# A change to a kernel

A Trainium2 kernel in raw Bass. Each change is traced through the code before it is run; then its result is given, and at the end why.

## The inputs

From the reference program:

~~~python
D_MODEL = 1024
BATCH = 1
SEQ = 512
DEPTH = 1
HEAD_DIM = 64
N_MOBA_HEADS = 6
N_FOX_HEADS = 6
CONV_CH = 256
MOBA_W = N_MOBA_HEADS * HEAD_DIM
FOX_W = N_FOX_HEADS * HEAD_DIM
MIX_W = MOBA_W + FOX_W + CONV_CH
SPLIT_SIZES = [MOBA_W, MOBA_W, MOBA_W, FOX_W, FOX_W, FOX_W, N_FOX_HEADS, CONV_CH, CONV_CH, CONV_CH]
IN_W = int(sum(SPLIT_SIZES))
SPLIT_IDX = [int(v) for v in np.cumsum(SPLIT_SIZES)[:-1]]
MOBA_BLOCK = 256
MOBA_TOPK = 3
MOBA_Q_CHUNK = 32
FOX_Q_BLOCK = 128
CONV_WIDTH = 3
REL_BUCKETS = 32
REL_MAX_DIST = 128
D_FF = -(-8 * D_MODEL // (3 * 256)) * 256
RMS_EPS = 1e-6
kernel_name = "hybrid_moba_fox_shortconv_block"
_drawn_inputs = setup_inputs
def setup_inputs(seed: int = 0) -> dict:
    key = jax.random.key(seed)
    ks = jax.random.split(key, 14)
    f32 = jnp.float32
    nrm = lambda k, shape, s: (jax.random.normal(k, shape, f32) * s).astype(f32)
    return {
        "x": nrm(ks[0], (BATCH, SEQ, D_MODEL), 1.0),
        "w_in": nrm(ks[1], (DEPTH, D_MODEL, IN_W), D_MODEL ** -0.5),
        "b_f": 2.0 + nrm(ks[2], (DEPTH, N_FOX_HEADS), 0.1),
        "conv_w": nrm(ks[3], (DEPTH, CONV_WIDTH, CONV_CH), CONV_WIDTH ** -0.5),
        "w_out": nrm(ks[4], (DEPTH, MIX_W, D_MODEL), MIX_W ** -0.5),
        "rel_bias": nrm(ks[5], (REL_BUCKETS, N_MOBA_HEADS), 0.5),
        "g_pre_mix": 1.0 + nrm(ks[6], (DEPTH, D_MODEL), 0.05),
        "g_post_mix": 1.0 + nrm(ks[7], (DEPTH, D_MODEL), 0.05),
        "g_pre_ffn": 1.0 + nrm(ks[8], (DEPTH, D_MODEL), 0.05),
        "g_post_ffn": 1.0 + nrm(ks[9], (DEPTH, D_MODEL), 0.05),
        "w_gate": nrm(ks[10], (DEPTH, D_MODEL, D_FF), D_MODEL ** -0.5),
        "w_up": nrm(ks[11], (DEPTH, D_MODEL, D_FF), D_MODEL ** -0.5),
        "w_down": nrm(ks[12], (DEPTH, D_FF, D_MODEL), D_FF ** -0.5),
    }
def setup_inputs(seed=0):
    import zlib
    import numpy as np
    out = dict(_drawn_inputs(seed))
    spreads = {}
    factors = {'b_f': 18.787}
    for name, (base, spread) in spreads.items():
        noise = np.random.default_rng([zlib.crc32(name.encode()), seed]).standard_normal(out[name].shape)
        drawn = base * np.exp(spread * noise) if base else spread * noise
        out[name] = __import__('jax').numpy.asarray(drawn.astype(out[name].dtype))
    for name, factor in factors.items():
        out[name] = (out[name] * factor).astype(out[name].dtype)
    return out
~~~

## The kernel

This version passes the check below. Parts that the changes do not touch are left out, as marked.

~~~python
from contextlib import ExitStack
import concourse.bass as bass
from concourse import mybir
ALU = mybir.AluOpType
ACT = mybir.ActivationFunctionType
F32 = mybir.dt.float32
F32R = mybir.dt.float32r
BF16 = mybir.dt.bfloat16
P = 128
SEQ = 512
D = 1024
TT = SEQ // P
KT = D // P
DH = 64
N_MOBA = 6
N_FOX = 6
PAIRS = (N_MOBA + N_FOX) // 2
MOBA_PAIRS = N_MOBA // 2
CONV_CH = 256
D_FF = 2816
FT = D_FF // P
MOBA_W = N_MOBA * DH
FOX_W = N_FOX * DH
EPS = 1e-6
SCALE = DH ** -0.5
MASKED = -1.0e30
BUCKETS = 32
REL = 640
U_WOUT = 24
U_GU = U_WOUT + KT
U_DOWN = U_GU + 2 * FT
WOUT_ORDER = [6, 0, 1, 2, 3, 4, 7, 5]
RAW = 4
LOOP_DOWN = 16
LAST = FT - LOOP_DOWN
PROJ = (0, 1)
SBANK = (2, 3)
TBANK = (4, 5)
OBANK = 6
VTBANK = 7
MIX_BANKS = (2, 0, 2, 0)
GU_BANKS = ((6, 7), (2, 3))
DOWN_BANKS = (0, 4, 6, 2)
STEPS = 8 * PAIRS
def group(p, j):
    return j if p == 0 else 4 + 3 * (p - 1) + j
F_GROUP = 3
CONV_GROUP = group(PAIRS, 0)
GROUPS = CONV_GROUP + 6
def unit_group(u):
    return group(u // 3, u % 3)
def has_hi(G):
    return G != F_GROUP and G < CONV_GROUP and (G if G < 3 else G - 4) % 3 != 2
def finished(g):
    if g < 0:
        return []
    p, s = divmod(g, 8)
    if p < PAIRS - 1:
        return [group(p + 1, j) for j in range(3) if (8 * j + 7) // 3 == s]
    if p == PAIRS - 1:
        return [CONV_GROUP + m for m in range(6) if (8 * m + 7) // 6 == s]
    return []
def splits_at(g):
    if g < 0:
        return []
    p, s = divmod(g, 8)
    if p < PAIRS - 1:
        ahead = {0: 3 * p + 5, 4: 3 * p + 6, 5: 3 * p + 7}
    else:
        ahead = dict(zip((0, 1, 2, 3, 4, 6, 7, 8), range(3 * PAIRS + 2, U_WOUT + 4)))
        s = g - 8 * (PAIRS - 1)
    return [ahead[s]] if s in ahead else []
def hybrid_block(nc, x, w_in_units, w_f, b_f, conv_w, w_out, rel_bias, bucket_onehot, g_pre_mix, g_post_mix,
                 g_pre_ffn, g_post_ffn, w_gate_units, w_up_units, w_down, out):
    rel_rows = nc.dram_tensor("rel_rows", (N_MOBA, REL), F32, kind="Internal")
    cum_rows = nc.dram_tensor("cum_rows", (N_FOX, SEQ), F32, kind="Internal")
    with ExitStack() as ctx:
        def sem(name):
            return ctx.enter_context(nc.semaphore(name))
        base = (nc.sbuf_base + 63) // 64 * 64
        KB = 1024
        def at(name, offset, shape, dt=F32):
            return nc.alloc_sbuf_tensor_at(name, shape, dt, offset=base + offset)
        o = 0
        x_sb = at("x_sb", o, [P, TT, D]); o += 16 * KB
# ... lines 86 to 88 left out
        lact_hi = at("lact_hi", o + 8 * KB, [P, LAST, SEQ], F32R)
        lact_lo = at("lact_lo", o + 20 * KB, [P, LAST, SEQ], F32R); o += 32 * KB
# ... lines 91 to 93 left out
        last_hi = [at(f"last_hi{n}", last_at[n], [P, KT, P], F32R) for n in range(4)]
        last_lo = [at(f"last_lo{n}", last_at[n] + 4 * KB, [P, KT, P], F32R) for n in range(4)]
# ... lines 96 to 99 left out
        w_hi = [at(f"w_hi{n}", o + 8 * KB * n, [P, KT, P], F32R) for n in range(4)]
        w_lo = [at(f"w_lo{n}", o + 8 * KB * n + 4 * KB, [P, KT, P], F32R) for n in range(4)]; o += 32 * KB
# ... lines 102 to 112 left out
        q_hl, q_lh, k_hl = [None] * 2, [None] * 2, [None] * 2
# ... lines 114 to 123 left out
        bias = at("bias", a + 62 * KB, [P, 2, 2, SEQ])
        ext_hi = [at(f"ext_hi{n}", a + 8 * KB * n, [P, KT, P], F32R) for n in range(4)]
        ext_lo = [at(f"ext_lo{n}", a + 8 * KB * n + 4 * KB, [P, KT, P], F32R) for n in range(4)]
# ... lines 127 to 137 left out
        g_post_ffn_b = at("g_post_ffn_b", a + 64 * KB, [P, D])
        ff_y = at("ff_y", a, [P, TT, D])
        ff_sq = at("ff_sq", a + 16 * KB, [P, D])
# ... lines 141 to 147 left out
        wf_hi = at("wf_hi", o, [P, KT, N_FOX], F32R); o += 192
        wf_lo = at("wf_lo", o, [P, KT, N_FOX], F32R); o += 192
        eps = at("eps", o, [P, 1]); o += 32
        bf_c = at("bf_c", o, [N_FOX, 1]); o += 32
        relb = at("relb", o, [BUCKETS + 1, N_MOBA]); o += 32
        sumsq = at("sumsq", o, [P, 4, TT]); o += 64
        std = at("std", o, [P, 4, TT]); o += 64
        rstd = at("rstd", o, [P, 4, TT]); o += 64
        neg_max = at("neg_max", o, [P, STEPS]); o += 192
        row_sum = at("row_sum", o, [P, STEPS]); o += 192
        row_inv = at("row_inv", o, [P, STEPS]); o += 192
        assert base + o <= nc.sbuf_usable_end, (base + o, nc.sbuf_usable_end)
        onehot = at("onehot", a + 62 * KB, [BUCKETS + 1, REL])
        rel_row = at("rel_row", a + 65 * KB, [N_MOBA, REL])
# ... lines 162 to 166 left out
        bank = ctx.enter_context(nc.psum_tensor("bank", [P, 8, SEQ], F32))
# ... lines 168 to 173 left out
        rel_out = sem("rel_out")
# ... lines 175 to 177 left out
        out_done = sem("out_done")
        consts_done = sem("consts_done")
        after_set = sem("after_set")
        rel_done = sem("rel_done")
        rel_copied = sem("rel_copied")
        sq_done = sem("sq_done")
        std_done = sem("std_done")
# ... lines 185 to 190 left out
        lo_done = sem("lo_done")
        wf_hi_done = sem("wf_hi_done")
        wf_lo_done = sem("wf_lo_done")
        proj_done = sem("proj_done")
        proj_hi = sem("proj_hi")
        proj_read = sem("proj_read")
        swapped = sem("swapped")
        vT_done = sem("vT_done")
        v_hi_done = sem("v_hi_done")
        v_lo_done = sem("v_lo_done")
        f_z_done = sem("f_z_done")
        f_log_done = sem("f_log_done")
        f_cum_done = sem("f_cum_done")
# ... lines 204 to 211 left out
        pv_done = sem("pv_done")
# ... lines 213 to 216 left out
        conv_lo = sem("conv_lo")
        mix_unit_used = sem("mix_unit_used")
# ... lines 219 to 227 left out
        silu_done = sem("silu_done")
        act_done = sem("act_done")
        act_hi_done = sem("act_hi_done")
        act_lo_done = sem("act_lo_done")
        down_done = sem("down_done")
        down_tile = sem("down_tile")
        ff_normed = sem("ff_normed")
        y_done = sem("y_done")
        SQ1, SQ2, SQ3, SQ4 = range(4)
        def norm_no(n, t):
            return {SQ1: t + 1, SQ2: TT + 2 * t + 1, SQ3: TT + 2 * t + 2, SQ4: 3 * TT + t + 1}[n]
        def split_slot(u):
            if U_WOUT + 4 <= u < U_GU:
                return ext_hi[u - U_WOUT - 4], ext_lo[u - U_WOUT - 4]
            if U_GU <= u < U_GU + 2:
                return fst_hi[u - U_GU], fst_lo[u - U_GU]
            if u >= U_DOWN + LOOP_DOWN:
                return last_hi[u - U_DOWN - LOOP_DOWN], last_lo[u - U_DOWN - LOOP_DOWN]
            return w_hi[u % 4], w_lo[u % 4]
        block = ctx.enter_context(nc.Block())
        @block.sync
        def _(sp):
            def load(u, src, free_value=None):
                if free_value is not None:
                    sp.wait_ge(lo_done, free_value)
                sp.dma_start(raw[u % RAW][:, :, :], src).then_inc(raw_in[u % RAW], 16)
            def unit(w, n):
                return w[n].rearrange("p (k n) -> p k n", n=P)
            def rows(w, k):
                return w[P * k:P * (k + 1), :].rearrange("p (k n) -> p k n", n=P)
            for t in range(TT):
                sp.dma_start(x_sb[:, t, :], x[P * t:P * (t + 1), :]).then_inc(x_in[t], 16)
            load(0, unit(w_in_units, 0))
            sp.dma_start(g_mix_c[:, :], g_pre_mix).then_inc(small_in, 16)
            sp.dma_start(bf_c[:, :], b_f).then_inc(small_in, 16)
            sp.dma_start(conv_w_c[:, :, :], conv_w).then_inc(small_in, 16)
            load(1, unit(w_in_units, 1))
            load(2, unit(w_in_units, 2))
            sp.dma_start(relb[0:BUCKETS, :], rel_bias).then_inc(tables_in, 16)
            sp.dma_start(onehot[:, :], bucket_onehot).then_inc(tables_in, 16)
            sp.dma_start(wf_raw[:, :, :], w_f).then_inc(wf_in, 16)
            for u in range(3, U_WOUT):
                load(u, unit(w_in_units, u), u - RAW + 1 if u >= RAW else None)
            for n, k in enumerate(WOUT_ORDER):
                load(U_WOUT + n, rows(w_out, k), U_WOUT + n - RAW + 1)
            with sp.Fori(0, FT // 2) as i:
                for j in range(4):
                    w = (w_gate_units, w_up_units)[j % 2]
                    load(U_GU + j, w[bass.ds(i * 2 + j // 2, 1)].rearrange("o p (k n) -> (o p) k n", n=P),
                         i * 4 + (U_GU + j - RAW + 1))
            with sp.Fori(0, LOOP_DOWN // 4) as i:
                for j in range(4):
                    load(U_DOWN + j, w_down[bass.ds(i * (4 * P) + P * j, P), :].rearrange("p (k n) -> p k n", n=P),
                         i * 4 + (U_DOWN + j - RAW + 1))
            for f in range(LOOP_DOWN, FT):
                load(U_DOWN + f, rows(w_down, f), U_DOWN + f - RAW + 1)
            for t in range(TT):
                sp.wait_ge(y_done, t + 1)
                sp.dma_start(out[P * t:P * (t + 1), :], ff_y[:, t, :]).then_inc(out_done, 16)
            sp.wait_ge(out_done, 16 * TT)
        @block.gpsimd
        def _(pool):
            nc.gpsimd.memset(eps[:, :], EPS).then_inc(consts_done, 1)
            nc.gpsimd.memset(ident[:, :], 1.0).then_inc(consts_done, 1)
            nc.gpsimd.memset(ident_b[:, :], 1.0).then_inc(consts_done, 1)
            nc.gpsimd.memset(mask_b[:, :], 0.0).then_inc(consts_done, 1)
            pool.wait_ge(consts_done, 4)
            for m in (ident, ident_b):
                nc.gpsimd.affine_select(out=m[:, :], in_=m[:, :], compare_op=ALU.is_equal, fill=0.0, base=0,
                                        pattern=[[-1, P]], channel_multiplier=1).then_inc(consts_done, 1)
            nc.gpsimd.affine_select(out=mask_b[:, :], in_=mask_b[:, :], compare_op=ALU.is_ge, fill=MASKED, base=0,
                                    pattern=[[-1, P]], channel_multiplier=1).then_inc(consts_done, 1)
            nc.gpsimd.memset(f_one[:, :], 1.0).then_inc(consts_done, 1)
            pool.wait_ge(sq_done, TT)
            for m in (v_hi[0], v_lo[0], v_hi[1], v_lo[1]):
                nc.gpsimd.memset(m[:, :, 1, :].bitcast(F32), 0.0).then_inc(consts_done, 1)
            pool.wait_ge(rel_copied, 2)
            pool.dma_start(rel_rows.ap(), rel_row[:, :]).then_inc(rel_out, 16)
            for p in range(PAIRS):
                s = p % 2
                if p == 0:
                    pool.wait_ge(rel_out, 16)
                if p == MOBA_PAIRS:
                    pool.wait_ge(cum_out, 16)
                if p >= 2:
                    pool.wait_ge(biased, 8 * (p - 1))
                for h in range(2):
                    if p < MOBA_PAIRS:
                        src = bass.AP(rel_rows, (2 * p + h) * REL, [[1, P], [1, SEQ]])
                    else:
                        src = bass.AP(cum_rows, (2 * (p - MOBA_PAIRS) + h) * SEQ, [[0, P], [1, SEQ]])
                    pool.dma_start(bias[:, s, h, :], src).then_inc(bias_in[s], 16)
                pool.wait_ge(proj_read, group(p, 0) + 1)
                if p == 0:
                    pool.wait_ge(consts_done, 12)
                for n in range(4):
                    h, to = divmod(n, 2)
                    if 4 * p + n:
                        pool.wait_ge(swapped, 4 * p + n)
                    nc.gpsimd.tensor_copy(q_lh[s][DH * to:DH * (to + 1), h, :],
                                          q_hl[s][DH - DH * to:P - DH * to, h, :]).then_inc(swapped, 1)
                if p == 0:
                    pool.wait_ge(f_cum_done, 1)
                    pool.dma_start(cum_rows.ap(), f_cum[:, :]).then_inc(cum_out, 16)
            pool.wait_ge(pv_done, 2 * PAIRS)
            pool.wait_ge(biased, STEPS)
            pool.dma_start(g_post_mix_b[:, :], g_post_mix.partition_broadcast(P)).then_inc(g_mix_in, 16)
            pool.dma_start(g_pre_ffn_b[:, :], g_pre_ffn.partition_broadcast(P)).then_inc(g_mix_in, 16)
            pool.wait_ge(sq_done, 3 * TT)
            pool.dma_start(g_post_ffn_b[:, :], g_post_ffn.partition_broadcast(P)).then_inc(g_ffn_in, 16)
        @block.scalar
        def _(act_e):
            def split(u, value=None):
                hi, _ = split_slot(u)
                v = u if value is None else value
                act_e.wait_ge(raw_in[u % RAW], 16 * (v // RAW + 1) if value is None else value)
                nc.scalar.copy(hi[:, :, :], raw[u % RAW][:, :, :]).then_inc(hi_done, 1)
            def sum_squares(n, t, src, junk):
                nc.scalar.activation(junk, src, ACT.Square, accum_out=sumsq[:, n, t:t + 1]).then_inc(sq_done, 1)
                act_e.wait_ge(sq_done, norm_no(n, t))
                nc.scalar.activation(std[:, n, t:t + 1], sumsq[:, n, t:t + 1], ACT.Sqrt, bias=eps[:, :],
                                     scale=1.0 / D).then_inc(std_done, 1)
# ... lines 350 to 379 left out
            def evac_v(p):
                act_e.wait_ge(vT_done, p + 1)
                if p >= 2:
                    act_e.wait_ge(pv_done, 2 * (p - 1))
                nc.scalar.copy(v_hi[p % 2][:, :, 0:3:2, :],
                               bank[:, VTBANK, :].rearrange("p (j h d) -> p j h d", j=TT, h=2)).then_inc(v_hi_done, 1)
            def evac_pT(g):
                i = g % 4
                act_e.wait_ge(t_done, g + 1)
                if g >= 4:
                    act_e.wait_ge(pv_done, g // 4)
                nc.scalar.copy(pT_hi[:, 0:i + 1, P * i:P * (i + 1)],
                               bank[:, TBANK[g % 2], 0:P * (i + 1)].rearrange("p (j q) -> p j q", q=P)
                               ).then_inc(pT_hi_done, 1)
            def evac_o(p):
                act_e.wait_ge(pv_done, 2 * p + 2)
                nc.scalar.copy(cat_hi[:, p, :], bank[:, OBANK, :]).then_inc(o_hi, 1)
            def forget_log():
                act_e.wait_ge(f_z_done, 2)
                nc.scalar.activation(f_abs[:, :], f_abs[:, :], ACT.Exp, scale=-1.0).then_inc(f_log_done, 1)
                act_e.wait_ge(f_log_done, 1)
                nc.scalar.activation(f_log[:, :], f_abs[:, :], ACT.Ln, bias=1.0).then_inc(f_log_done, 1)
# ... lines 402 to 406 left out
            for g in range(STEPS + 2):
# ... lines 408 to 411 left out
                        act_e.wait_ge(t_done, g - 1)
                    n = P * (g % 4 + 1)
                    nc.scalar.activation(probs[:, g % 2, 0:n], logits[:, g % 2, 0:n], ACT.Exp, scale=-1.0,
                                         bias=neg_max[:, g:g + 1], accum_out=row_sum[:, g:g + 1]
                                         ).then_inc(exp_done, 1)
                for u in splits_at(g):
                    if 4 <= u:
                        act_e.wait_ge(proj_done, unit_group(u - 4) + 1)
                    split(u)
                if g >= 1:
                    for G in finished(g - 1):
                        evac_hi(G)
                if p < PAIRS and s == 2:
                    evac_v(p)
# ... lines 426 to 429 left out
                if g >= 9 and (g - 9) % 8 == 1:
                    evac_o((g - 9) // 8)
                if g - 8 * (PAIRS - 1) in conv_hi_at:
                    c = conv_hi_at[g - 8 * (PAIRS - 1)]
                    act_e.wait_ge(proj_read, CONV_GROUP + 3 * c + 3)
                    nc.scalar.copy(cat_hi[:, 6 + c, :], conv_o[:, :]).then_inc(conv_hi, 1)
            act_e.wait_ge(pv_done, 2 * PAIRS - 2)
            split(U_WOUT + 4)
            act_e.wait_ge(t_done, STEPS)
            split(U_WOUT + 5)
            evac_o(PAIRS - 1)
            split(U_WOUT + 6)
            split(U_WOUT + 7)
            split(U_GU)
            split(U_GU + 1)
            def evac_h2(t):
                for b in range(2):
                    act_e.wait_ge(h2T_done, 2 * t + b + 1)
                    nc.scalar.copy(hn_hi[:, 4 * b:4 * b + 4, P * t:P * (t + 1)],
                                   bank[:, TBANK[b], :].rearrange("p (k q) -> p k q", q=P)).then_inc(h2_hi, 1)
            for t in range(TT):
                if t == TT - 1:
                    for n in range(2):
                        act_e.wait_ge(mix_unit_used, 3 + n)
                        split(U_GU + 2 + n)
                if t >= 1:
                    evac_h2(t - 1)
                act_e.wait_ge(mix_done, t + 1)
                b = MIX_BANKS[t]
                sum_squares(SQ2, t, bank[:, b:b + 2, :].rearrange("p a n -> p (a n)"), mix_sq[:, :])
# ... lines 460 to 462 left out
            def silu(f, par):
                act_e.wait_ge(gate_done, f + 1)
                if isinstance(f, int) and f == 0:
                    act_e.wait_ge(up_done, 1)
                if not isinstance(f, int) or f >= 2:
                    act_e.wait_ge(act_done, f - 1)
                nc.scalar.activation(silu_g[:, par, :], bank[:, GU_BANKS[par][0], :], ACT.Silu).then_inc(silu_done, 1)
            def split_gu(f, par):
                act_e.wait_ge(up_done, f + 1)
                for n in range(2):
                    u = U_GU + 4 + 2 * par + n
                    split(u, f * 8 + (16 * (u // RAW + 1) - 8 * par))
            def act_split(f, n):
                dst = act_hi[:, n, :] if n < 2 else lact_hi[:, n - 2, :]
                nc.scalar.copy(dst, act[:, f, :]).then_inc(act_hi_done, 1)
# ... lines 478 to 488 left out
            def down_turn(i, j):
                act_e.wait_ge(down_done, i * 4 + (j + 1))
                split(U_DOWN + 4 + j, i * 16 + 16 * ((U_DOWN + 4) // RAW + 1))
                if isinstance(i, int):
                    act_split(4 * i + j + 2, j % 2)
                else:
                    nc.scalar.copy(act_hi[:, j % 2, :], act[:, bass.ds(i * 4 + (j + 2), 1), :].rearrange(
                        "p o n -> p (o n)")).then_inc(act_hi_done, 1)
# ... lines 497 to 502 left out
                act_split(f + 2, n)
                split(U_DOWN + LOOP_DOWN + n)
            for n in range(LAST):
                act_split(LOOP_DOWN + n, 2 + n)
                if n + 2 < LAST:
                    split(U_DOWN + LOOP_DOWN + n + 2)
            for t in range(TT):
                act_e.wait_ge(down_tile, t + 1)
                b = DOWN_BANKS[t]
                sum_squares(SQ4, t, bank[:, b:b + 2, :].rearrange("p a n -> p (a n)"), ff_sq[:, :])
        @block.vector
        def _(dve):
            def split(u, value=None):
                hi, lo = split_slot(u)
                dve.wait_ge(hi_done, u + 1 if value is None else value)
                nc.vector.tensor_tensor(lo[:, :, :], raw[u % RAW][:, :, :], hi[:, :, :],
                                        ALU.subtract).then_inc(lo_done, 1)
            def inverse_std(n, t):
                dve.wait_ge(std_done, norm_no(n, t))
                nc.vector.reciprocal(rstd[:, n, t:t + 1], std[:, n, t:t + 1]).then_inc(rstd_done, 1)
                dve.wait_ge(rstd_done, norm_no(n, t))
            nc.vector.memset(relb[BUCKETS:BUCKETS + 1, :], MASKED).then_inc(after_set, 1)
# ... lines 525 to 588 left out
            def forget_z():
                dve.wait_ge(proj_done, F_GROUP + 1)
                nc.vector.tensor_scalar(f_z[:, :], bank[0:N_FOX, PROJ[F_GROUP % 2], :], bf_c[:, :], None, ALU.add
                                        ).then_inc(proj_read, 1)
                dve.wait_ge(proj_read, F_GROUP + 1)
                nc.vector.tensor_scalar(f_abs[:, :], f_z[:, :], -1.0, None, ALU.mult).then_inc(f_z_done, 1)
                dve.wait_ge(f_z_done, 1)
                nc.vector.tensor_tensor(f_abs[:, :], f_z[:, :], f_abs[:, :], ALU.max).then_inc(f_z_done, 1)
            def forget_cum():
                dve.wait_ge(f_log_done, 2)
                nc.vector.scalar_tensor_tensor(out=f_z[:, :], in0=f_z[:, :], scalar=0.0, in1=f_log[:, :],
                                               op0=ALU.min, op1=ALU.subtract).then_inc(f_z_done, 1)
                dve.wait_ge(f_z_done, 3)
                dve.wait_ge(consts_done, 8)
                nc.vector.tensor_tensor_scan(f_cum[:, :], f_one[:, :], f_z[:, :], 0.0, ALU.mult,
                                             ALU.subtract).then_inc(f_cum_done, 1)
            def evac_v(p):
                dve.wait_ge(v_hi_done, p + 1)
                nc.vector.tensor_tensor(v_lo[p % 2][:, :, 0:3:2, :],
                                        bank[:, VTBANK, :].rearrange("p (j h d) -> p j h d", j=TT, h=2),
                                        v_hi[p % 2][:, :, 0:3:2, :], ALU.subtract).then_inc(v_lo_done, 1)
            def evac_pT(g):
                i = g % 4
                dve.wait_ge(pT_hi_done, g + 1)
                nc.vector.tensor_tensor(pT_lo[:, 0:i + 1, P * i:P * (i + 1)],
                                        bank[:, TBANK[g % 2], 0:P * (i + 1)].rearrange("p (j q) -> p j q", q=P),
                                        pT_hi[:, 0:i + 1, P * i:P * (i + 1)], ALU.subtract).then_inc(pT_lo_done, 1)
            def evac_o(p):
                dve.wait_ge(o_hi, p + 1)
                nc.vector.tensor_tensor(cat_lo[:, p, :], bank[:, OBANK, :], cat_hi[:, p, :], ALU.subtract
                                        ).then_inc(o_lo, 1)
# ... lines 620 to 628 left out
            for g in range(STEPS + 2):
# ... lines 630 to 666 left out
                    evac_o((g - 9) // 8)
                if g - 8 * (PAIRS - 1) in conv_lo_at:
                    c = conv_lo_at[g - 8 * (PAIRS - 1)]
                    dve.wait_ge(conv_hi, c + 1)
                    nc.vector.tensor_tensor(cat_lo[:, 6 + c, :], conv_o[:, :], cat_hi[:, 6 + c, :], ALU.subtract
                                            ).then_inc(conv_lo, 1)
            split(U_WOUT + 4)
            split(U_WOUT + 5)
            evac_o(PAIRS - 1)
            for u in range(U_WOUT + 6, U_GU + 2):
                split(u)
            def evac_h2(t):
                for b in range(2):
                    dve.wait_ge(h2_hi, 2 * t + b + 1)
                    nc.vector.tensor_tensor(hn_lo[:, 4 * b:4 * b + 4, P * t:P * (t + 1)],
                                            bank[:, TBANK[b], :].rearrange("p (k q) -> p k q", q=P),
                                            hn_hi[:, 4 * b:4 * b + 4, P * t:P * (t + 1)], ALU.subtract
                                            ).then_inc(h2_lo, 1)
# ... lines 685 to 707 left out
            def gated(f, par):
                dve.wait_ge(silu_done, f + 1)
                dve.wait_ge(up_done, f + 1)
                dst = act[:, f, :] if isinstance(f, int) else \
                    act[:, bass.ds(f, 1), :].rearrange("p o n -> p (o n)")
                nc.vector.tensor_tensor(dst, bank[:, GU_BANKS[par][1], :], silu_g[:, par, :], ALU.mult
                                        ).then_inc(act_done, 1)
                for n in range(2):
                    split(U_GU + 4 + 2 * par + n, f * 2 + (U_GU + 4 + n + 1))
            def act_split(f, n, count):
                hi = act_hi[:, n, :] if n < 2 else lact_hi[:, n - 2, :]
                lo = act_lo[:, n, :] if n < 2 else lact_lo[:, n - 2, :]
                src = act[:, f, :] if isinstance(f, int) else act[:, bass.ds(f, 1), :].rearrange("p o n -> p (o n)")
                dve.wait_ge(act_hi_done, count)
                nc.vector.tensor_tensor(lo, src, hi, ALU.subtract).then_inc(act_lo_done, 1)
# ... lines 723 to 738 left out
            for n in range(LAST):
                act_split(LOOP_DOWN + n, 2 + n, LOOP_DOWN + n + 1)
                if n + 2 < LAST:
                    split(U_DOWN + LOOP_DOWN + n + 2)
            dve.wait_ge(g_ffn_in, 16)
            dve.wait_ge(act_lo_done, FT)
            for t in range(TT):
                inverse_std(SQ4, t)
                b = DOWN_BANKS[t]
                nc.vector.scalar_tensor_tensor(out=ff_y[:, t, :], in0=bank[:, b:b + 2, :].rearrange("p a n -> p (a n)"),
                                               scalar=rstd[:, SQ4, t:t + 1], in1=g_post_ffn_b[:, :], op0=ALU.mult,
                                               op1=ALU.mult).then_inc(ff_normed, 1)
                dve.wait_ge(ff_normed, t + 1)
                nc.vector.tensor_tensor(ff_y[:, t, :], ff_y[:, t, :], x_sb[:, t, :], ALU.add).then_inc(y_done, 1)
        @block.tensor
        def _(pe):
            def product(out_ap, st, mv, first, last, check=False):
                (sh, sl), (mh, ml) = st, mv
                nc.tensor.matmul(out_ap, sh, mh, start=first, stop=False, skip_group_check=check)
                nc.tensor.matmul(out_ap, sh, ml, start=False, stop=False, skip_group_check=check)
                return nc.tensor.matmul(out_ap, sl, mh, start=False, stop=last, skip_group_check=check)
            pe.wait_ge(consts_done, 5)
            for t in range(TT):
                pe.wait_ge(xn_done, t + 1)
# ... lines 763 to 773 left out
            def proj_step(G, u, k):
                if k == 0:
                    pe.wait_ge(lo_done, u + 1)
                    if G >= 2:
                        pe.wait_ge(proj_read, G - 1)
                hi, lo = w_hi[u % 4], w_lo[u % 4]
                mm = product(bank[:, PROJ[G % 2], :], (hi[:, k, :], lo[:, k, :]), (hn_hi[:, k, :], hn_lo[:, k, :]),
                             k == 0, k == KT - 1)
                if k == KT - 1:
                    mm.then_inc(proj_done, 1)
            def relative_rows():
                pe.wait_ge(tables_in, 32)
                pe.wait_ge(after_set, 1)
                nc.tensor.matmul(bank[0:N_MOBA, OBANK, :], relb[:, :], onehot[:, 0:SEQ], start=True, stop=True)
                nc.tensor.matmul(bank[0:N_MOBA, VTBANK, 0:REL - SEQ], relb[:, :], onehot[:, SEQ:REL], start=True,
                                 stop=True).then_inc(rel_done, 1)
# ... lines 790 to 799 left out
            for k in range(KT):
                mm = product(bank[0:P, PROJ[F_GROUP % 2], :][0:N_FOX], (wf_hi[:, k, :], wf_lo[:, k, :]),
                             (hn_hi[:, k, :], hn_lo[:, k, :]), k == 0, k == KT - 1)
            mm.then_inc(proj_done, 1)
            def logits_step(g):
                p, s = divmod(g, 8)
                h, i = divmod(s, 4)
                n = P * (i + 1)
                if s == 0:
                    pe.wait_ge(proj_read, group(p, 1) + 1)
                    pe.wait_ge(swapped, 4 * p + 4)
                if g >= 2:
                    pe.wait_ge(biased, g - 1)
                b = SBANK[g % 2]
                q = slice(P * i, P * (i + 1))
                k_ap = k_hl[p % 2][:, h, 0:n]
                nc.tensor.matmul(bank[:, b, 0:n], q_hl[p % 2][:, h, q], k_ap, start=True, stop=False,
# ... lines 817 to 824 left out
            def transpose_step(g):
                i = g % 4
                pe.wait_ge(normed, g + 1)
                if g >= 2:
                    pe.wait_ge(pT_lo_done, g - 1)
                for j in range(i + 1):
                    mm = nc.tensor.transpose(bank[:, TBANK[g % 2], P * j:P * (j + 1)],
                                             probs[:, g % 2, P * j:P * (j + 1)], ident[:, :])
                mm.then_inc(t_done, 1)
            def pv(head):
                p, h = divmod(head, 2)
                pe.wait_ge(pT_lo_done, 4 * head + 4)
                pe.wait_ge(v_lo_done, p + 1)
                if h == 0 and p >= 1:
                    pe.wait_ge(o_lo, p)
                for j in range(TT):
                    vh = v_hi[p % 2][:, j, h:h + 2, :].rearrange("p a d -> p (a d)")
                    vl = v_lo[p % 2][:, j, h:h + 2, :].rearrange("p a d -> p (a d)")
                    mm = product(bank[:, OBANK, P * j:SEQ], (vh, vl),
                                 (pT_hi[:, j, P * j:SEQ], pT_lo[:, j, P * j:SEQ]),
                                 h == 0 and j == 0, h == 1 and j == TT - 1, check=True)
                mm.then_inc(pv_done, 1)
            def v_tokens(p):
                pe.wait_ge(proj_read, group(p, 2) + 1)
                if p >= 1:
                    pe.wait_ge(v_lo_done, p)
                for j in range(TT):
                    mm = nc.tensor.transpose(bank[:, VTBANK, P * j:P * (j + 1)], vT[:, P * j:P * (j + 1)],
                                             ident[:, :])
                mm.then_inc(vT_done, 1)
            def mix_part(t, n):
                k = WOUT_ORDER[n]
                if t == 0:
                    pe.wait_ge(lo_done, U_WOUT + n + 1)
                    if k < PAIRS:
                        pe.wait_ge(o_lo, k + 1)
                    else:
                        pe.wait_ge(conv_lo, k - PAIRS + 1)
                hi, lo = split_slot(U_WOUT + n)
                for h in range(2):
                    c = slice(4 * h, 4 * h + 4)
                    mm = product(bank[:, MIX_BANKS[t] + h, :],
                                 (cat_hi[:, k, P * t:P * (t + 1)], cat_lo[:, k, P * t:P * (t + 1)]),
                                 (hi[:, c, :].rearrange("p k n -> p (k n)"), lo[:, c, :].rearrange("p k n -> p (k n)")),
                                 n == 0, n == KT - 1)
                if t == TT - 1 and n < 7:
                    mm.then_inc(mix_unit_used, 1)
                if n == KT - 1:
                    mm.then_inc(mix_done, 1)
# ... lines 874 to 897 left out
            def h2_tokens(t):
                pe.wait_ge(h2_done, t + 1)
                for b in range(2):
                    if t >= 1:
                        pe.wait_ge(h2_lo, 2 * t - 1 + b)
                    else:
                        pe.wait_ge(pT_lo_done, STEPS)
                    for k in range(4 * b, 4 * b + 4):
                        mm = nc.tensor.transpose(bank[:, TBANK[b], P * (k % 4):P * (k % 4 + 1)],
                                                 mix_y[:, t % 2, P * k:P * (k + 1)], ident[:, :])
                    mm.then_inc(h2T_done, 1)
            for t in range(1, TT):
                if t == 1:
                    pe.wait_ge(proj_read, GROUPS)
                else:
                    pe.wait_ge(mix_normed, t - 1)
                for n in range(KT):
                    mix_part(t, n)
                    if n == 5:
                        h2_tokens(t - 1)
            def ff_half(slot, b, tokens):
                for k in range(KT):
                    mm = product(bank[:, b, tokens], (slot[0][:, k, :], slot[1][:, k, :]),
                                 (hn_hi[:, k, tokens], hn_lo[:, k, tokens]), k == 0, k == KT - 1)
                return mm
            pe.wait_ge(lo_done, U_GU + 2)
            pe.wait_ge(h2_lo, 2 * (TT - 1))
            pe.wait_ge(o_lo, PAIRS)
            pe.wait_ge(v_lo_done, PAIRS)
            early, late, every = slice(0, SEQ - P), slice(SEQ - P, SEQ), slice(0, SEQ)
# ... lines 928 to 938 left out
            ff_half(g1, GU_BANKS[1][0], late).then_inc(gate_done, 1)
            pe.wait_ge(lo_done, U_GU + 4)
            ff_half(u1, GU_BANKS[1][1], every).then_inc(up_done, 1)
            with pe.Fori(1, FT // 2) as i:
                for par in range(2):
                    pe.wait_ge(lo_done, i * 4 + (U_GU + 2 * par + 2))
                    pe.wait_ge(act_done, i * 2 + (par - 1))
                    for n, done in enumerate((gate_done, up_done)):
                        s = 2 * par + n
                        ff_half((w_hi[s], w_lo[s]), GU_BANKS[par][n], every).then_inc(done, 1)
            def down(units, acts, t, first, last):
                for h in range(2):
                    c = slice(4 * h, 4 * h + 4)
                    mm = product(bank[:, DOWN_BANKS[t] + h, :],
                                 (acts[0][:, P * t:P * (t + 1)], acts[1][:, P * t:P * (t + 1)]),
                                 (units[0][:, c, :].rearrange("p k n -> p (k n)"),
                                  units[1][:, c, :].rearrange("p k n -> p (k n)")), first, last)
                return mm
            pe.wait_ge(mix_normed, TT)
            def down_turn(j, count, first):
                pe.wait_ge(act_lo_done, count)
                for t in range(TT):
                    if first and t >= 2:
                        pe.wait_ge(act_done, FT - TT + 1 + t)
                    mm = down((w_hi[j], w_lo[j]), (act_hi[:, j % 2, :], act_lo[:, j % 2, :]), t, first, False)
                mm.then_inc(down_done, 1)
            for j in range(4):
                pe.wait_ge(lo_done, U_DOWN + j + 1)
                down_turn(j, j + 1, j == 0)
            with pe.Fori(1, LOOP_DOWN // 4) as i:
                for j in range(4):
                    pe.wait_ge(lo_done, i * 4 + (U_DOWN + j + 1))
                    down_turn(j, i * 4 + (j + 1), False)
            for t in range(TT):
                for n in range(LAST):
                    if t == 0:
                        pe.wait_ge(lo_done, U_DOWN + LOOP_DOWN + n + 1)
                        pe.wait_ge(act_lo_done, LOOP_DOWN + n + 1)
                    mm = down((last_hi[n], last_lo[n]), (lact_hi[:, n, :], lact_lo[:, n, :]), t, False,
                              n == LAST - 1)
                mm.then_inc(down_tile, 1)
def bucket_table():
    import math
    import numpy as np
    dist = np.maximum(np.arange(REL) - (P - 1), 0)
    exact = BUCKETS // 2
    far = np.log(np.maximum(dist, 1).astype(np.float32) / np.float32(exact)) / np.float32(math.log(128 / exact))
    large = np.minimum(exact + (far * np.float32(BUCKETS - exact)).astype(np.int32), BUCKETS - 1)
    bucket = np.where(dist < exact, dist, large)
    bucket = np.where(np.arange(REL) < P - 1, BUCKETS, bucket)
    return (np.arange(BUCKETS + 1)[:, None] == bucket[None, :]).astype(np.float32)
def kernel(x, w_in, b_f, conv_w, w_out, rel_bias, g_pre_mix, g_post_mix, g_pre_ffn, g_post_ffn, w_gate, w_up,
# ... lines 991 to 994 left out
    def units(w):
        w = np.asarray(w)
        n = w.shape[1] // P
        return np.ascontiguousarray(w.reshape(KT, P, n, P).transpose(2, 1, 0, 3).reshape(n, P, KT * P))
# ... lines 999 to 1024 left out
    for name, a in arrays.items():
        a = np.ascontiguousarray(a)
        ins[f"in_{name}"] = a
        args.append(nc.dram_tensor(f"in_{name}", a.shape, mybir.dt.from_np(a.dtype), kind="ExternalInput").ap())
    out = nc.dram_tensor("out", (SEQ, D), F32, kind="ExternalOutput").ap()
# ... lines 1030 to 1033 left out
~~~

## The check

Each version is built for the chip and then run in the instruction-level simulator with its race detector on. The run must end, and the outputs must be finite and agree with the reference within bounds. A version can fail by a data race, a semaphore race, a deadlock, NaN or inf, wrong values, a read of memory that it has not written, or a refusal by the build. The simulator fills memory that was never written with NaN and refuses most reads of bytes that still belong to an earlier tile.

## Change 1, to the kernel above

~~~diff
--- before.py
+++ after.py
@@ -47,8 +47,14 @@
 F_GROUP = 3
 CONV_GROUP = group(PAIRS, 0)
 GROUPS = CONV_GROUP + 6
+WOUT_SLOT = (0, 1, "ext0", 2, 3, "ext1", "ext2", "ext3")
 def unit_group(u):
     return group(u // 3, u % 3)
+def slot_groups(u):
+    if u < U_WOUT:
+        return unit_group(u - 4) + 1
+    slot = WOUT_SLOT[u - U_WOUT]
+    return unit_group(U_WOUT - 4 + slot) + 1 if isinstance(slot, int) else 0
 def has_hi(G):
     return G != F_GROUP and G < CONV_GROUP and (G if G < 3 else G - 4) % 3 != 2
 def finished(g):
@@ -65,11 +71,9 @@
         return []
     p, s = divmod(g, 8)
     if p < PAIRS - 1:
-        ahead = {0: 3 * p + 5, 4: 3 * p + 6, 5: 3 * p + 7}
-    else:
-        ahead = dict(zip((0, 1, 2, 3, 4, 6, 7, 8), range(3 * PAIRS + 2, U_WOUT + 4)))
-        s = g - 8 * (PAIRS - 1)
-    return [ahead[s]] if s in ahead else []
+        return [u for at, u in ((0, 3 * p + 5), (4, 3 * p + 6), (5, 3 * p + 7)) if at == s]
+    s = g - 8 * (PAIRS - 1)
+    return [3 * PAIRS + 2 + n for n, at in enumerate((0, 1, 2, 3, 4, 6, 6, 7, 8)) if at == s]
 def hybrid_block(nc, x, w_in_units, w_f, b_f, conv_w, w_out, rel_bias, bucket_onehot, g_pre_mix, g_post_mix,
                  g_pre_ffn, g_post_ffn, w_gate_units, w_up_units, w_down, out):
     rel_rows = nc.dram_tensor("rel_rows", (N_MOBA, REL), F32, kind="Internal")
@@ -151,6 +155,8 @@
         bf_c = at("bf_c", o, [N_FOX, 1]); o += 32
         relb = at("relb", o, [BUCKETS + 1, N_MOBA]); o += 32
         sumsq = at("sumsq", o, [P, 4, TT]); o += 64
+        half_sum = at("half_sum", o, [P, 2]); o += 32
+        half_eps = at("half_eps", o, [P, 1]); o += 32
         std = at("std", o, [P, 4, TT]); o += 64
         rstd = at("rstd", o, [P, 4, TT]); o += 64
         neg_max = at("neg_max", o, [P, STEPS]); o += 192
@@ -194,7 +200,7 @@
         proj_done = sem("proj_done")
         proj_hi = sem("proj_hi")
         proj_read = sem("proj_read")
-        swapped = sem("swapped")
+        swapped = [sem(f"swapped{n}") for n in range(2)]
         vT_done = sem("vT_done")
         v_hi_done = sem("v_hi_done")
         v_lo_done = sem("v_lo_done")
@@ -231,14 +237,19 @@
         act_lo_done = sem("act_lo_done")
         down_done = sem("down_done")
         down_tile = sem("down_tile")
+        half_eps_done = sem("half_eps_done")
+        half_scaled = sem("half_scaled")
         ff_normed = sem("ff_normed")
         y_done = sem("y_done")
         SQ1, SQ2, SQ3, SQ4 = range(4)
         def norm_no(n, t):
             return {SQ1: t + 1, SQ2: TT + 2 * t + 1, SQ3: TT + 2 * t + 2, SQ4: 3 * TT + t + 1}[n]
         def split_slot(u):
-            if U_WOUT + 4 <= u < U_GU:
-                return ext_hi[u - U_WOUT - 4], ext_lo[u - U_WOUT - 4]
+            if U_WOUT <= u < U_GU:
+                slot = WOUT_SLOT[u - U_WOUT]
+                if isinstance(slot, int):
+                    return w_hi[slot], w_lo[slot]
+                return ext_hi[int(slot[3])], ext_lo[int(slot[3])]
             if U_GU <= u < U_GU + 2:
                 return fst_hi[u - U_GU], fst_lo[u - U_GU]
             if u >= U_DOWN + LOOP_DOWN:
@@ -281,10 +292,14 @@
                          i * 4 + (U_DOWN + j - RAW + 1))
             for f in range(LOOP_DOWN, FT):
                 load(U_DOWN + f, rows(w_down, f), U_DOWN + f - RAW + 1)
-            for t in range(TT):
+            for t in range(TT - 1):
                 sp.wait_ge(y_done, t + 1)
                 sp.dma_start(out[P * t:P * (t + 1), :], ff_y[:, t, :]).then_inc(out_done, 16)
-            sp.wait_ge(out_done, 16 * TT)
+            for h in range(2):
+                sp.wait_ge(y_done, TT + h)
+                sp.dma_start(out[P * (TT - 1):SEQ, SEQ * h:SEQ * (h + 1)], ff_y[:, TT - 1, SEQ * h:SEQ * (h + 1)]
+                             ).then_inc(out_done, 16)
+            sp.wait_ge(out_done, 16 * (TT + 1))
         @block.gpsimd
         def _(pool):
             nc.gpsimd.memset(eps[:, :], EPS).then_inc(consts_done, 1)
@@ -301,9 +316,13 @@
             pool.wait_ge(sq_done, TT)
             for m in (v_hi[0], v_lo[0], v_hi[1], v_lo[1]):
                 nc.gpsimd.memset(m[:, :, 1, :].bitcast(F32), 0.0).then_inc(consts_done, 1)
-            pool.wait_ge(rel_copied, 2)
-            pool.dma_start(rel_rows.ap(), rel_row[:, :]).then_inc(rel_out, 16)
-            for p in range(PAIRS):
+            def swap(p):
+                s = p % 2
+                pool.wait_ge(proj_hi, 2 * p + 1)
+                pool.dma_start(q_lh[s][DH:P, :, :], q_hl[s][0:DH, :, :]).then_inc(swapped[s], 16)
+                pool.wait_ge(proj_read, group(p, 0) + 1)
+                pool.dma_start(q_lh[s][0:DH, :, :], q_hl[s][DH:P, :, :]).then_inc(swapped[s], 16)
+            def load_bias(p):
                 s = p % 2
                 if p == 0:
                     pool.wait_ge(rel_out, 16)
@@ -317,16 +336,14 @@
                     else:
                         src = bass.AP(cum_rows, (2 * (p - MOBA_PAIRS) + h) * SEQ, [[0, P], [1, SEQ]])
                     pool.dma_start(bias[:, s, h, :], src).then_inc(bias_in[s], 16)
-                pool.wait_ge(proj_read, group(p, 0) + 1)
-                if p == 0:
-                    pool.wait_ge(consts_done, 12)
-                for n in range(4):
-                    h, to = divmod(n, 2)
-                    if 4 * p + n:
-                        pool.wait_ge(swapped, 4 * p + n)
-                    nc.gpsimd.tensor_copy(q_lh[s][DH * to:DH * (to + 1), h, :],
-                                          q_hl[s][DH - DH * to:P - DH * to, h, :]).then_inc(swapped, 1)
-                if p == 0:
+            swap(0)
+            pool.wait_ge(rel_copied, 2)
+            pool.dma_start(rel_rows.ap(), rel_row[:, :]).then_inc(rel_out, 16)
+            for p in range(PAIRS):
+                load_bias(p)
+                if p >= 1:
+                    swap(p)
+                if p == 1:
                     pool.wait_ge(f_cum_done, 1)
                     pool.dma_start(cum_rows.ap(), f_cum[:, :]).then_inc(cum_out, 16)
             pool.wait_ge(pv_done, 2 * PAIRS)
@@ -415,8 +432,11 @@
                                          bias=neg_max[:, g:g + 1], accum_out=row_sum[:, g:g + 1]
                                          ).then_inc(exp_done, 1)
                 for u in splits_at(g):
-                    if 4 <= u:
-                        act_e.wait_ge(proj_done, unit_group(u - 4) + 1)
+                    if slot_groups(u):
+                        act_e.wait_ge(proj_done, slot_groups(u))
+                    else:
+                        act_e.wait_ge(pv_done, 2 * PAIRS - 2)
+                        act_e.wait_ge(vT_done, PAIRS)
                     split(u)
                 if g >= 1:
                     for G in finished(g - 1):
@@ -433,8 +453,6 @@
                     c = conv_hi_at[g - 8 * (PAIRS - 1)]
                     act_e.wait_ge(proj_read, CONV_GROUP + 3 * c + 3)
                     nc.scalar.copy(cat_hi[:, 6 + c, :], conv_o[:, :]).then_inc(conv_hi, 1)
-            act_e.wait_ge(pv_done, 2 * PAIRS - 2)
-            split(U_WOUT + 4)
             act_e.wait_ge(t_done, STEPS)
             split(U_WOUT + 5)
             evac_o(PAIRS - 1)
@@ -450,7 +468,7 @@
             for t in range(TT):
                 if t == TT - 1:
                     for n in range(2):
-                        act_e.wait_ge(mix_unit_used, 3 + n)
+                        act_e.wait_ge(mix_unit_used, 4 + n)
                         split(U_GU + 2 + n)
                 if t >= 1:
                     evac_h2(t - 1)
@@ -506,10 +524,22 @@
                 act_split(LOOP_DOWN + n, 2 + n)
                 if n + 2 < LAST:
                     split(U_DOWN + LOOP_DOWN + n + 2)
-            for t in range(TT):
+            for t in range(TT - 1):
                 act_e.wait_ge(down_tile, t + 1)
                 b = DOWN_BANKS[t]
                 sum_squares(SQ4, t, bank[:, b:b + 2, :].rearrange("p a n -> p (a n)"), ff_sq[:, :])
+            t, b = TT - 1, DOWN_BANKS[TT - 1]
+            for h in range(2):
+                act_e.wait_ge(down_tile, TT + h)
+                nc.scalar.activation(ff_sq[:, 0:SEQ], bank[:, b + h, :], ACT.Square,
+                                     accum_out=half_sum[:, h:h + 1]).then_inc(sq_done, 1)
+                act_e.wait_ge(sq_done, norm_no(SQ4, t) + h)
+                if h == 0:
+                    nc.scalar.activation(half_eps[:, :], half_sum[:, 0:1], ACT.Identity, bias=eps[:, :],
+                                         scale=1.0 / D).then_inc(half_eps_done, 1)
+                    act_e.wait_ge(half_eps_done, 1)
+            nc.scalar.activation(std[:, SQ4, t:t + 1], half_sum[:, 1:2], ACT.Sqrt, bias=half_eps[:, :],
+                                 scale=1.0 / D).then_inc(std_done, 1)
         @block.vector
         def _(dve):
             def split(u, value=None):
@@ -670,7 +700,6 @@
                     dve.wait_ge(conv_hi, c + 1)
                     nc.vector.tensor_tensor(cat_lo[:, 6 + c, :], conv_o[:, :], cat_hi[:, 6 + c, :], ALU.subtract
                                             ).then_inc(conv_lo, 1)
-            split(U_WOUT + 4)
             split(U_WOUT + 5)
             evac_o(PAIRS - 1)
             for u in range(U_WOUT + 6, U_GU + 2):
@@ -742,7 +771,7 @@
                     split(U_DOWN + LOOP_DOWN + n + 2)
             dve.wait_ge(g_ffn_in, 16)
             dve.wait_ge(act_lo_done, FT)
-            for t in range(TT):
+            for t in range(TT - 1):
                 inverse_std(SQ4, t)
                 b = DOWN_BANKS[t]
                 nc.vector.scalar_tensor_tensor(out=ff_y[:, t, :], in0=bank[:, b:b + 2, :].rearrange("p a n -> p (a n)"),
@@ -750,6 +779,17 @@
                                                op1=ALU.mult).then_inc(ff_normed, 1)
                 dve.wait_ge(ff_normed, t + 1)
                 nc.vector.tensor_tensor(ff_y[:, t, :], ff_y[:, t, :], x_sb[:, t, :], ALU.add).then_inc(y_done, 1)
+            t, b = TT - 1, DOWN_BANKS[TT - 1]
+            halves = (slice(0, SEQ), slice(SEQ, D))
+            for h, c in enumerate(halves):
+                dve.wait_ge(sq_done, norm_no(SQ4, t) + h)
+                nc.vector.tensor_tensor(ff_y[:, t, c], bank[:, b + h, :], g_post_ffn_b[:, c], ALU.mult
+                                        ).then_inc(half_scaled, 1)
+            inverse_std(SQ4, t)
+            dve.wait_ge(half_scaled, 2)
+            for c in halves:
+                nc.vector.scalar_tensor_tensor(out=ff_y[:, t, c], in0=ff_y[:, t, c], scalar=rstd[:, SQ4, t:t + 1],
+                                               in1=x_sb[:, t, c], op0=ALU.mult, op1=ALU.add).then_inc(y_done, 1)
         @block.tensor
         def _(pe):
             def product(out_ap, st, mv, first, last, check=False):
@@ -807,7 +847,7 @@
                 n = P * (i + 1)
                 if s == 0:
                     pe.wait_ge(proj_read, group(p, 1) + 1)
-                    pe.wait_ge(swapped, 4 * p + 4)
+                    pe.wait_ge(swapped[p % 2], 32 * (p // 2 + 1))
                 if g >= 2:
                     pe.wait_ge(biased, g - 1)
                 b = SBANK[g % 2]
@@ -913,7 +953,7 @@
                     pe.wait_ge(mix_normed, t - 1)
                 for n in range(KT):
                     mix_part(t, n)
-                    if n == 5:
+                    if n == (5 if t == TT - 1 else 6):
                         h2_tokens(t - 1)
             def ff_half(slot, b, tokens):
                 for k in range(KT):
@@ -946,8 +986,8 @@
                     for n, done in enumerate((gate_done, up_done)):
                         s = 2 * par + n
                         ff_half((w_hi[s], w_lo[s]), GU_BANKS[par][n], every).then_inc(done, 1)
-            def down(units, acts, t, first, last):
-                for h in range(2):
+            def down(units, acts, t, first, last, halves=range(2)):
+                for h in halves:
                     c = slice(4 * h, 4 * h + 4)
                     mm = product(bank[:, DOWN_BANKS[t] + h, :],
                                  (acts[0][:, P * t:P * (t + 1)], acts[1][:, P * t:P * (t + 1)]),
@@ -970,13 +1010,14 @@
                     pe.wait_ge(lo_done, i * 4 + (U_DOWN + j + 1))
                     down_turn(j, i * 4 + (j + 1), False)
             for t in range(TT):
-                for n in range(LAST):
-                    if t == 0:
-                        pe.wait_ge(lo_done, U_DOWN + LOOP_DOWN + n + 1)
-                        pe.wait_ge(act_lo_done, LOOP_DOWN + n + 1)
-                    mm = down((last_hi[n], last_lo[n]), (lact_hi[:, n, :], lact_lo[:, n, :]), t, False,
-                              n == LAST - 1)
-                mm.then_inc(down_tile, 1)
+                for halves in ((range(2),) if t < TT - 1 else ((0,), (1,))):
+                    for n in range(LAST):
+                        if t == 0:
+                            pe.wait_ge(lo_done, U_DOWN + LOOP_DOWN + n + 1)
+                            pe.wait_ge(act_lo_done, LOOP_DOWN + n + 1)
+                        mm = down((last_hi[n], last_lo[n]), (lact_hi[:, n, :], lact_lo[:, n, :]), t, False,
+                                  n == LAST - 1, halves)
+                    mm.then_inc(down_tile, 1)
 def bucket_table():
     import math
     import numpy as np
~~~

### Trace

1. Hunks in diff order.
 - `WOUT_SLOT`, `slot_groups`, `splits_at`: the slot and step of units 24 to 31.
 - `half_sum`, `half_eps`: 64 bytes of SBUF.
 - `swapped` becomes two semaphores; `half_eps_done` and `half_scaled` are new.
 - `split_slot`: w_out units go to `w_hi/w_lo` 0..3 or `ext` 0..3.
 - SP: the last output tile is stored in two halves.
 - Pool: four `tensor_copy` per pair become two DMAs (`swap`); `cum_rows` moves to p = 1; `pool.wait_ge(consts_done, 12)` goes.
 - ACT: split waits, unit 28 moved into the loop, `mix_unit_used` 4 + n, a two-half SQ4.
 - DVE: unit 28 moved, two-half final norm.
 - PE: `swapped` wait, place of `h2_tokens`, `down` by halves.

2. Split schedule. In the last pair the steps (0,1,2,3,4,6,6,7,8) take units 20..28. The loop's tail takes 29, then 30 and 31. Each unit occurs once, in order, on both ACT and DVE, so `hi_done` and `lo_done` still count u + 1.
 - Unit 24 goes to w0, held by unit 20: `unit_group(20)` = group(6,2) = 21, wait 22.
 - Unit 25 goes to w1, held by 21. Unit 27 goes to w2, held by 22. Unit 28 goes to w3, held by 23: `unit_group(23)` = 24, wait 25 = GROUPS.
 - Does raw loading stall? Unit 26's load waits for `lo_done` 23, met by unit 22. No cycle.

3. Unit 26 goes to ext0 at g = 46, earlier than ext0's old first use. Its waits are `pv_done` 10 and `vT_done` 6. `pv_done` 10 needs head 9, whose probabilities end at g = 39, and `vT_done` 6 is already met by `evac_v(5)` at g = 42. So there is no deadlock. The names that lie at `a` to `a + 8 KB` are in left-out lines, so the alias cannot be fully settled.

4. Reuse after the mix. U_GU + 2 = 34 goes to w2 and 35 to w3. These slots now hold n = 3 and n = 4. At t = 3 `mix_unit_used` reaches 4 after n = 3 and 5 after n = 4; the waits are 4 and 5. Exact. For t = 3 `h2_tokens(2)` stays after n = 5, so PE reaches 5 before it needs ACT. At t = 1 and 2 the call after n = 6 still precedes n = 7, which signals `mix_done`; `evac_h2(t - 1)` is issued before ACT waits for `mix_done` t + 1. No cycle.

5. Final tile. SQ4 for t = 3 has number 16. Half 0 raises `sq_done` to 16 and half 1 to 17. DVE waits for 16, then 17, so it reads banks 2 and 3 after ACT has read them. PE writes bank 3 while ACT reads bank 2: different banks. `down_tile` ends at 5, with waits 4 and 5. `std_done` still ends at 16.
 - `half_eps` = half_sum0/D + eps, waited for by `half_eps_done` 1; the Sqrt adds half_sum1/D. This is the same value.
 - DVE writes `ff_y` scaled by g, waits for `half_scaled` 2 and `rstd_done`, then multiplies and adds x. `y_done` runs 3, 4, 5; SP waits for 4 and 5; `out_done` is 16 * 5. It closes.
 - Each DVE op has at most one PSUM tensor. `ff_sq` starts at a + 16 KB, past `ff_y`. All legal.

6. Swap values and counts. Hi rows 0..63 go to rows 64..127 and lo rows go to 0..63, as the copies did. Each pair raises its parity's semaphore by 32; PE waits for 32, 64, 96 for p // 2 = 0, 1, 2. Only the full amount of both DMAs meets the wait, so the Trainium skill's warning about two DMAs sharing one semaphore (DMA page) does not bite.
 - Can pair p + 2's increment meet pair p's wait? `load_bias(p + 2)` first waits for `biased` 8(p + 1), after PE passed that wait. No.
 - The same wait protects `q_lh[s]` from overwriting while logits read it.
 - `proj_hi >= 2 * p + 1` fits two hi groups per pair by `has_hi`. How `evac_hi` increments is left out.

7. Pool order. `swap(0)` precedes `rel_copied`; nothing shown makes q of pair 0 wait for `rel_out`. `cum_rows` is written after `swap(1)` and its wait is at p = 3. It closes.

8. The removed `consts_done` wait. Pool issues four memsets of `v_hi[0]`, `v_lo[0]`, `v_hi[1]`, `v_lo[1]` at `[:, :, 1, :]`, taking `consts_done` from 8 to 12. These zeros are read by `pv`: `v_hi[p % 2][:, j, h:h + 2, :]` contains index 1 for both h = 0 and h = 1.
 - What ordered the read before? Pool waited for `consts_done` 12, then copied with `swapped` increments, and PE waited for `swapped` before logits, hence before pv.
 - What orders it now? Pool issues the memsets, waits for `proj_hi` 1, and issues a DMA of `q_lh`. No wait after the memsets involves `consts_done`.
 - `pv(0)` itself waits for `pT_lo_done` 4 and `v_lo_done` 1. Those come from DVE; `evac_v` on ACT waits for `vT_done`, on DVE for `v_hi_done`. The visible `consts_done` waits are 4 (Pool), 5 (PE) and 8 (`forget_cum`). None reaches 12.

9. Could Pool's queue order supply the edge? The Trainium skill (GPSIMD Engine Reference) says completion gates what waits on an instruction's semaphore and does not hold back the next Pool instruction; a core starts the next one while others still write. A software DMA's descriptors come from a pair of these cores, and the page does not say that the DMA's completion covers the other cores' memsets. The kernel follows this: `pool.wait_ge(consts_done, 4)` stands between memset and `affine_select` on one engine. Likewise bias DMAs give no edge. A top-level left-out line could hold a wait for 12, but none is shown.

10. Weighing. The memsets come early in time, so the zeros very probably land and values stay right; the failure would be the detector's: Pool's write and PE's read of `v_hi`/`v_lo` index 1 have no printed chain. Everything else traced closes, apart from the ext0 alias and `evac_hi`'s increments in left-out lines. The forecast is a data race at `pv(0)`, with doubt because the detector may count Pool's program order before a DMA it issues.

Verdict before the run: it fails with a data race (chance of passing: 40 in 100).

### Result

The version failed with a data race.

~~~text
RaceCondition: Single-core race (core 0)
READ(v_hi0_78) without proper synchronization with prior op WRITE(v_hi0_78) which is Pool instruction #14, but this READ is only synchronized with Pool instructions through #10.
Prior Instruction I-347 :  PL Memset wait:S[sq_done]>=4 out=[dt.float32@v_hi0_78_set+64:[[768, 128], [192, 4], [1, 64]]] mode=Const constant=0  update:S[consts_done]++1
Current Instruction I-2301 :  PE Matmult wait:S[v_lo_done]>=1 out=[dt.float32@bank_set+3072:[[4096, 128], [1, 512]]] in=[dt.float32r@pT_hi_83_set:[[2048, 128], [1, 512]], dt.float32r@v_hi0_78_set:[[768, 128], [1, 128]]] start_tensor_calc=True stop_tensor_calc=False tile_size=(128, 128) tile_position=(0, 0) 
~~~

## Trying a fix

Step 8 found this. Prior memset I-347 is `v_hi[0]`'s zero fill, raising `consts_done` to 9; I-2301 is `pv(0)`'s matmul, waiting for `v_lo_done` 1. "Through #10", with #14 the memset, fits PE's wait for 5. A wait for 12 at `pv(0)` covers all four fills.

~~~diff
--- before.py
+++ after.py
@@ -874,4 +874,6 @@
             def pv(head):
                 p, h = divmod(head, 2)
+                if head == 0:
+                    pe.wait_ge(consts_done, 12)
                 pe.wait_ge(pT_lo_done, 4 * head + 4)
                 pe.wait_ge(v_lo_done, p + 1)
~~~

The counts are 4 memsets, 3 selects, `f_one` and 4 fills, so 12 means that every fill has completed. PE then has a direct edge before its first read of either slot. Pool reaches the fills after `sq_done` 4, without waiting for `pv`, so no cycle arises. What remains is a fault that this stop hid: the memory under ext0, or a left-out line around the swap and the final halves. Chance of passing: 85 in 100.

The patched version failed with a data race.

~~~text
RaceCondition: Single-core race (core 0)
WRITE(fst_lo0_110) without proper synchronization with prior op READ(conv_o_95) which is DVE instruction #351, but this WRITE is only synchronized with DVE instructions through #350.
Prior Instruction I-1774 : DVE TensorTensor wait:S[conv_hi]>=2 out=[dt.float32r@cat_lo_55_set+3584:[[4096, 128], [1, 512]]] in=[dt.float32@conv_o_95_set:[[512, 128], [1, 512]], dt.float32r@cat_hi_54_set+3584:[[4096, 128], [1, 512]]] op=AluOpType.subtract  update:S[conv_lo]++1
Current Instruction I-1784 : DVE TensorTensor wait:S[hi_done]>=33 out=[dt.float32r@fst_lo0_110_set:[[1024, 128], [1, 1024]]] in=[dt.float32@raw0_66_set:[[1024, 128], [1, 1024]], dt.float32r@fst_hi0_108_set:[[1024, 128], [1, 1024]]] op=AluOpType.subtract  update:S[lo_done]++1
~~~

### A second try, on top of the first

The first fault is gone; another that it hid shows. I-1774, DVE #351, is the loop's conv split c = 1, reading `conv_o`. I-1784 is `split(U_GU)`, unit 32, writing `fst_lo[0]` over it. Its wait, `hi_done` 33, leads back through ACT and raw load 32 to `lo_done` 32 - 4 + 1 = 29, unit 28's split. That split used to follow the loop, hence #351. Change 1 deleted the `split(U_WOUT + 4)` there and issues it inside the loop, likely as #350. Unit 33's load waits for 30, unit 29's split, still after the loop, so its slots keep their order. The repair must make DVE wait for #351's completion: its increment is `conv_lo` 2, and a wait before the tail's splits of units 30 to 33 keeps the new schedule.

~~~diff
--- before.py
+++ after.py
@@ -703,4 +703,5 @@
             split(U_WOUT + 5)
             evac_o(PAIRS - 1)
+            dve.wait_ge(conv_lo, 2)
             for u in range(U_WOUT + 6, U_GU + 2):
                 split(u)
~~~

`conv_lo` rises only in the two conv splits, both issued earlier on DVE, so the wait for 2 must be met and orders #351 before the write of `fst_lo[0]`. No increment is added. ACT's write of `fst_hi[0]` had to complete for `hi_done` 33 and raised nothing. A third fault, in the rest of the mix, the h2 order or the final halves, could still follow, since the run stopped before them. Chance of passing: 82 in 100.

The patched version passed the check.

The pass confirms both edges: `consts_done` 12 for `v_hi` and `v_lo`, and `conv_lo` 2 for `conv_o`; the patched version was not run on a chip. The patch cures both orderings and keeps the change's two-DMA swap and new split schedule. It gives up a little freedom: units 30 and 31 also wait for `conv_lo` 2, though the message concerns unit 32 alone. That unit 28's split is #350 rests on the left-out `conv_lo_at`.

## Why change 1 failed

Rule for the first fault: a consumer on another engine needs a semaphore path from the completion of each producer whose bytes it reads. It comes from the message, and the GPSIMD page agrees: completion gates only what waits on the instruction's semaphore. Before change 1, Pool's wait for `consts_done` 12 stood ahead of the copies, whose `swapped` increments PE awaited before the logits.

Rule for the second: where names share bytes, a write needs a path from the last read of the old name, even when both run on DVE. The runs show it, since the detector demanded the edge inside one engine. Before change 1, the split after the loop gave it by accident: the chain through the raw load counted an increment issued later than the conv split. Moving that split left the count as it was, but no longer past the read.

On a chip the memsets are issued long before `pv(0)`, so they have likely landed, but no printed wait guarantees it; harm there is not run.

The trace in hindsight. The forecast was right, by the real cause. Step 8 decided it, and step 9 ruled out Pool's queue order. The result settles step 10's doubt: the detector does not count Pool's program order before a DMA as completion of the memset. Step 3 rested on left-out addresses and step 6 on the left-out `evac_hi`. Step 10 counted everything else traced as closed apart from those two, but a second race stood behind the first. Step 2 checked that unit 28 still occurs once and in order, so that the counts hold; it did not ask what the unit's old place after the loop had ordered. The overlap of `conv_o` with `fst_lo[0]` lies in left-out lines, so only the second message shows it. With both waits in, the patched version passed.

To carry over. When Pool copies that signal a consumer become DMAs, and a wait on Pool's own memsets goes with them, check each memset's reader for another semaphore path; a later DMA's completion on that queue does not supply one. When a counted instruction moves earlier, check also what its increment used to cover: the count stays the same, while the instructions before it are fewer.
